# A change to a kernel

A Trainium2 kernel in Tile. Each change is traced through the code before it is run; then its result is given, and at the end why.

## The inputs

From the reference program:

~~~python
D_MODEL = 2048
BATCH = 1
SEQ = 256
DEPTH = 1
GRID_W = 64
GM_GROUPS = 8
GM_HEAD = 128
GM_WIDTH = GM_GROUPS * GM_HEAD
CHUNK = 128
NA_HEADS = 16
NA_HEAD_DIM = 64
NA_WIDTH = NA_HEADS * NA_HEAD_DIM
NA_KR = 8
NA_KC = 16
N_BRANCH = 2
IN_COLS = 2 * GM_WIDTH + 3 * NA_WIDTH + N_BRANCH * D_MODEL
D_FF = 5504
CONV_W = 3
RMS_EPS = 1e-6
LN_EPS = 1e-5
NEG_INF = -1e30
kernel_name = "hybrid_gmlp_natten_convffn_encoder"
_drawn_inputs = setup_inputs
def setup_inputs(seed: int = 0) -> dict:
    key = jax.random.key(seed)
    ks = jax.random.split(key, 17)
    f32 = jnp.float32
    n = lambda k, s: jax.random.normal(k, s, f32)
    return {
        "x": n(ks[0], (BATCH, SEQ, D_MODEL)),
        "norm_mix": 1.0 + 0.1 * n(ks[1], (DEPTH, D_MODEL)),
        "w_in": n(ks[2], (DEPTH, D_MODEL, IN_COLS)) * D_MODEL ** -0.5,
        "gm_ln_g": 1.0 + 0.1 * n(ks[3], (DEPTH, GM_WIDTH)),
        "gm_ln_b": 0.01 * n(ks[4], (DEPTH, GM_WIDTH)),
        "gm_w_s": n(ks[5], (DEPTH, GM_GROUPS, CHUNK, CHUNK)) * CHUNK ** -0.5,
        "gm_b_s": 1.0 + 0.1 * n(ks[6], (DEPTH, GM_GROUPS, CHUNK)),
        "na_rpb": 0.5 * n(ks[7], (DEPTH, NA_HEADS, 2 * NA_KR - 1, 2 * NA_KC - 1)),
        "w_branch": n(ks[8], (DEPTH, GM_WIDTH + NA_WIDTH, D_MODEL)) * GM_WIDTH ** -0.5,
        "w_out": n(ks[9], (DEPTH, D_MODEL, D_MODEL)) * D_MODEL ** -0.5,
        "norm_ffn": 1.0 + 0.1 * n(ks[10], (DEPTH, D_MODEL)),
        "w_up": n(ks[11], (DEPTH, D_MODEL, 2 * D_FF)) * D_MODEL ** -0.5,
        "conv_k": n(ks[12], (DEPTH, CONV_W, 2 * D_FF)) * CONV_W ** -0.5,
        "conv_b": 0.01 * n(ks[13], (DEPTH, 2 * D_FF)),
        "w_down": n(ks[14], (DEPTH, D_FF, D_MODEL)) * D_FF ** -0.5,
        "norm_final": 1.0 + 0.1 * n(ks[15], (D_MODEL,)),
    }
def setup_inputs(seed=0):
    import zlib
    import numpy as np
    out = dict(_drawn_inputs(seed))
    spreads = {}
    factors = {'gm_ln_b': 8.0, 'conv_b': 8.0}
    for name, (base, spread) in spreads.items():
        noise = np.random.default_rng([zlib.crc32(name.encode()), seed]).standard_normal(out[name].shape)
        drawn = base * np.exp(spread * noise) if base else spread * noise
        out[name] = __import__('jax').numpy.asarray(drawn.astype(out[name].dtype))
    for name, factor in factors.items():
        out[name] = (out[name] * factor).astype(out[name].dtype)
    return out
~~~

## The kernel

This version passes the check below. Parts that the changes do not touch are left out, as marked.

~~~python
from contextlib import ExitStack
import concourse.bass as bass
import concourse.tile as tile
from concourse import mybir
from concourse._compat import with_exitstack
from concourse.masks import make_identity
F32 = mybir.dt.float32
BF16 = mybir.dt.bfloat16
F32R = mybir.dt.float32r
AF = mybir.ActivationFunctionType
OP = mybir.AluOpType
AX = mybir.AxisListType
PSUM = bass.MemoryType.PSUM
T = 256
D = 2048
NT = T // 128
KD = D // 128
GMW = 1024
GMG = 8
HEADS = 16
NAW = 1024
DFF = 5504
NF = DFF // 128
IN_COLS = 2 * GMW + 3 * NAW + 2 * D
U0, V0, Q0, K0, VA0, GA0, GB0 = 0, 1024, 2048, 3072, 4096, 5120, 7168
RPB_R, RPB_C = 15, 31
NEG = -1e30
ROWS = T // 64
NBLK = 4
WIN = 32
WIN0 = (0, 8, 24, 32)
HPG = 4
RUN = (ROWS - 1) * RPB_C + WIN
RMS_EPS = 1e-6
LN_EPS = 1e-5
LOAD_AHEAD = 5
SPLIT_AHEAD = 3
WAKE = 9
V_QUADS, V_ORDER = ((5,), (0, 1, 6, 7, 8, 9, 10, 11, 12, 13, 2, 3, 4, 5, 14, 15))
VA_QUADS, VA_ORDER = ((2, 4, 6), (6, 7, 0, 1, 2, 3, 10, 11, 4, 5, 14, 15, 12, 13, 8, 9))
X_TURN = ((0, 0), (3, 1), (4, 2), (5, 3), (1, 4), (2, 5), (6, 6), (7, 9))
SPLIT_TO = (2, 4, 4, 7, 8, 8, 11, 12, 12)
STATS_AT, NORM_AT, LN_AT, LATE_AT, ATTN_AT = ((7, 8, 10, 11, 13, 14, 15, 16), 17, 31, 33, 2)
LOAD_ROWS, LOAD_WS, LOAD_LN, LOAD_LATE = ((8, 11, 14, 17), 30, (24, 26, 28), 20)
GELU_AT = (21, 18)
X_SUMS = ((1, 5, 6), (2, 12, 13), (6, 18, 19))
GATE_KEPT, GATE_MADE = (1, 2, 6), (0, 3, 4)
GATE_QUADS = ((0, 1, 2, 4, 5, 6),) * 2
GATE_ORDER = ((2, 3, 0, 1, 4, 5, 10, 11, 12, 13, 6, 7, 8, 9, 14, 15), (8, 9, 6, 7, 12, 13, 14, 15, 2, 3, 0, 1, 4, 5, 10, 11))
GATE_SPLIT = ({0: (2, 4, 3), 3: (1, 2, 1)}, {3: (2, 2, 2), 0: (4, 2, 1)})
GATE_TILES = (0, 1, 2, 0, 1, 2, 2, 1, 0)
GATE_FIRST = (40, (44, 46, 48, 48), (49, 51))
GATE_JOB = (3, (6, 6, 7, 7), (9, 12))
GATE_SUMS = ((0, 38, 40, "y4", "y5"), (3, 39, 40, "y6", "y7"))
GATE_LATE, Y_LATE, TURN_LATE = 7, 44, 2
KEEP_AT = (22, 25, 29)
OUT_PAIRS = (0, 1, 2, 3, 4)
OUT_SUMS = (1, 3, 6, 9, 13)
OUT_QUADS = ((1, 2, 3, 4, 5),) * 2
OUT_ORDER = ((10, 11, 0, 1, 6, 7, 2, 3, 8, 9, 4, 5, 12, 13, 14, 15),) * 2
OUT_SET = 3
OUT_JOB = (10, (15, 15, 15, 15), (17, 20))
OUT_SPLIT = ({3: (16, 14), 4: (5, 5)}, {3: (12, 10), 4: (12, 10)})
TURN_X2 = (13, 1)
# ... lines 65 to 77 stand in the diff
@with_exitstack
def trunk_kernel(ctx, tc, x, x_t, vecs, w_in, ln_g, ln_b, w_st, b_s, rpb, w_branch, w_out, w_up, w_down,
                 norm_final, out):
    nc = tc.nc
    ctx.enter_context(tc.manual_schedule())
    def pool(name, side="left", bufs=1, space=None):
        kw = {} if space is None else {"space": space}
        st = ExitStack()
        p = st.enter_context(tc.tile_pool(name=name, bufs=bufs, side=side, reuse_waits="tile", **kw))
        return p, st
    def keep(name, side="left", bufs=1, space=None):
        p, st = pool(name, side, bufs, space)
        ctx.push(st)
        return p
    psum = keep("psum", bufs=8, space=PSUM)
    const = keep("const")
    wpool = keep("weights")
    tmp = keep("tmp")
    hpool = keep("hT")
    turns, turns_st = pool("turns")
    turns = {"p": turns}
    ypool, y_st = pool("yT", "right")
    junk = tmp.tile([128, 512], F32, name="junk")
    def bank():
        return psum.tile([128, 512], F32, name="bank")
    pieces = []
    def plan(src, row0, nk, blocks):
        first = len(pieces)
        for k in range(0, nk, 2):
            pieces.append((src, row0 + k * 128, min(2, nk - k), blocks, 128 * src.shape[-1]))
        return first
    def plan_wide(src, row0, order, c0):
        first = len(pieces)
        for k in order:
            pieces.append((src, row0 + k * 128, 2, (c0, 512, 1, 0), 512))
        return first
    raw, split_t = {}, {}
    whole, units, halved = {}, {}, set()
    n_loaded = [0]
    n_split = [0]
    def load_to(n):
        while n_loaded[0] < min(n, len(pieces)):
            i = n_loaded[0]
            n_loaded[0] += 1
            if i in preload:
                for f in preload[i]:
                    f()
            src, r0, kn, (c0, cn, nb, cs), step = pieces[i]
            if i in halved:
                kn = 1
            w = wpool.tile([128, 2, 512], F32, name="wraw", bufs=LOAD_AHEAD)
            ld = src.shape[-1]
            if i == 0:
                for k in range(kn):
                    nc.sync.dma_start(w[:, k, :cn], src[r0:r0 + 128, c0 + k * step:c0 + k * step + cn])
            elif nb == 1:
                nc.sync.dma_start(
                    w[:, :kn, :cn],
                    bass.AP(tensor=src.tensor, offset=src.offset + r0 * ld + c0,
                            ap=[[ld, 128], [step, kn], [1, cn]]))
            else:
                for b in range(nb):
                    nc.sync.dma_start(
                        w[:, :kn, b * cn:(b + 1) * cn],
                        bass.AP(tensor=src.tensor, offset=src.offset + r0 * ld + c0 + b * cs,
                                ap=[[ld, 128], [step, kn], [1, cn]]))
            raw[i] = w
            if i in whole:
                whole[i] = w
    def split_to(n):
        while n_split[0] < min(n, len(pieces)):
            i = n_split[0]
            n_split[0] += 1
            src, r0, kn, (c0, cn, nb, cs), step = pieces[i]
            w = raw.pop(i)
            if i == len(pieces) - 1:
                h, l = (ff["twice"].tile([128, 2, 512], F32R, name=n) for n in ("h13", "l13"))
            else:
                h = wpool.tile([128, 2, 512], F32R, name="whi", bufs=SPLIT_AHEAD + 1)
                l = wpool.tile([128, 2, 512], F32R, name="wlo", bufs=SPLIT_AHEAD + 1)
# ... lines 158 to 175 left out
    def at(i, f):
        tasks.setdefault(i, []).append(f)
# ... lines 178 to 230 left out
    def run_group(g, by_block=0):
# ... lines 232 to 235 left out
        for i in range(n0, n1 - by_block):
            begin(i)
            h, l = split_t.pop(i)
            if ps is None:
# ... lines 240 to 280 left out
    def sum_acts_at(i, j, box, pair, room, name, early=False):
# ... lines 282 to 316 left out
    def weight_sums(i, box, room, halves=False):
# ... lines 318 to 340 left out
    def run_wide(g, tail=0):
# ... lines 342 to 357 left out
        for i in range(n0, n1 - tail):
            begin(i)
            q, r = divmod(i - n0, 2)
            if C is None and q in quads:
                c = [bank() for _ in range(8)]
                P, C = [c[0], c[3], c[5], c[4]], [c[1:3], c[6:]]
            elif C is None:
# ... lines 365 to 373 left out
            if r == 0:
                if P is None:
# ... lines 376 to 461 left out
    def split_pair(p, dsts, gs):
        for kk in range(2):
            nc.scalar.activation(dsts[kk][:, 0, :], p[:, kk * T:(kk + 1) * T], AF.Copy,
                                 scale=1.0 if gs is None else gs[:, kk:kk + 1])
        for kk in range(2):
            hi, lo, v = dsts[kk][:, 0, :].bitcast(F32), dsts[kk][:, 1, :], p[:, kk * T:(kk + 1) * T]
            if gs is None:
# ... lines 469 to 496 left out
    def open_y():
# ... lines 498 to 505 left out
        at(Y_LATE, rest)
# ... lines 507 to 536 left out
    def ln_stats():
# ... lines 538 to 544 left out
        box = {}
        def squares(t):
            for c in range(2):
                nc.scalar.activation(junk, gm_pool["v"][t][:, c * 512:(c + 1) * 512], AF.Square,
                                     bias=nm[:, t:t + 1], accum_out=s4[:, t, c:c + 1])
# ... lines 550 to 553 left out
        def normal(t):
            v = gm_pool["v"][t]
            nc.scalar.activation(v, v, AF.Identity, scale=box["r"][:, t:t + 1], bias=nr[:, t:t + 1])
# ... lines 557 to 606 left out
    at_pool = {}
    def ev_va_sums(P, i):
        def go():
            va = at_pool["va"] = [first_room(n, F32) for n in ("t13", "t24")]
            at_pool["va4"] = [[v[:, c] for c in range(2)] for v in va]
            post_sums(P, at_pool["va4"], junk)
        at(i + 1, go)
    def ev_va(ps, i):
        add_sums(ps, at_pool["va4"])
        va = at_pool["va"]
# ... lines 617 to 619 left out
        def windows(r):
            for b in range(NBLK):
                c0 = (r % 2) * 64 + WIN0[b]
                nc.gpsimd.dma_start(at_pool["v"][r * WIN:(r + 1) * WIN, b, :],
# ... lines 624 to 632 left out
    def ev_qk(j):
        def done(ps, i):
# ... lines 635 to 638 left out
            def spread():
                rb = st1["rb"]
                q = at_pool["p"].tile([128, 2, T], F32, name="qp")
# ... lines 642 to 645 left out
                at_pool["qk", j] = (q, a)
# ... lines 647 to 649 left out
    def bias_start(i, g):
        A = at_pool["p"]
        runs = []
        def load(b, r):
# ... lines 654 to 661 left out
        def keep_window(b):
            t, half = divmod(b, 2)
            own = slice(half * 64, (half + 1) * 64)
            bias = at_pool["bias", g][own, t]
# ... lines 666 to 670 left out
            def select(dst, src, n, side):
                sign, base, k0, k1 = side
                nc.gpsimd.affine_select(out=dst[:, :, k0:k1], in_=src[:, :, k0:k1] if src is dst else src,
                                        pattern=[[0, n], [4 * sign, k1 - k0]], compare_op=OP.is_ge, fill=NEG,
                                        base=base + 4 * sign * k0, channel_multiplier=sign)
            for h in range(HPG):
                run = runs[t][own, h]
                select(bias[:, 2 * (h % 2) + h // 2].rearrange("p (i k) -> p i k", k=WIN),
                       bass.AP(tensor=run.tensor, offset=run.offset, ap=[run.ap[0], [RPB_C, ROWS], [1, WIN]]),
                       ROWS, sides[0])
            m = bias.rearrange("p h (i k) -> p (h i) k", k=WIN)
            select(m, m, HPG * ROWS, sides[1])
        def mask(t):
            if t == 0:
                at_pool["bias", g] = A.tile([128, NT, HPG, 128], F32, name="bias")
            for b in (2 * t, 2 * t + 1):
                keep_window(b)
        for n in range(NBLK * ROWS):
            at(i + n // 4, lambda n=n: load(*divmod(n, ROWS)))
        for t in range(NT):
            at(i + 6 + t, lambda t=t: mask(t))
    def attend(j, i):
        A = at_pool["p"]
        box = {}
        last = HEADS // 4 - 1
        def scores():
            q, a = at_pool.pop(("qk", j))
# ... lines 698 to 708 left out
            sc = A.tile([128, 2, NT, 256], F32, name="sc")
            bias = at_pool["bias", j].rearrange("p t (s m) n -> p s t (m n)", s=2)
            for s in range(2):
                nc.vector.scalar_tensor_tensor(sc[:, s], pp[s].rearrange("p (t n) -> p t n", t=NT), 0.125,
                                               bias[:, s], op0=OP.mult, op1=OP.add)
            mx = const.tile([128, 8], F32, name="mx", bufs=2)
            sm = const.tile([128, 8], F32, name="sm", bufs=2)
            w = sc.rearrange("p s t (m n) -> p (s t m) n", m=2)
# ... lines 717 to 720 left out
        def soft(ns):
            w, mx, sm = box["p"], box["mx"], box["sm"]
            for n in ns:
                nc.scalar.activation(w[:, n], w[:, n], AF.Exp, bias=mx[:, n:n + 1], accum_out=sm[:, n:n + 1])
# ... lines 725 to 738 left out
        def apply():
            pT = box["pT"]
            pp = bank()
            for m in range(2):
                for b in range(NBLK):
                    for s in range(2):
                        h, q = 4 * j + 2 * m + s, (b % 2) * 64
                        nc.tensor.matmul(pp[s * 64:(s + 1) * 64, m * T + b * 64:m * T + (b + 1) * 64],
                                         at_pool["v"][:, b, h * 64:(h + 1) * 64],
                                         pT[:, 4 * s + 2 * (b // 2) + m, q:q + 64],
                                         start=True, stop=True, skip_group_check=True)
            at_pool["done"] = at_pool.get("done", 0) + 2
# ... lines 751 to 754 left out
        def point():
            if j > 1:
                at_pool["apply", j - 2]()
            if j:
                at_pool["turn", j - 1]()
            scores()
        def behind():
            at_pool["apply", j - 1]()
            turn()
        at_pool["turn", j], at_pool["apply", j] = turn, apply
# ... lines 765 to 801 left out
    def ev_branch(br, j):
        def done(ps, i):
# ... lines 804 to 806 left out
            if br == 1:
# ... lines 808 to 813 left out
                at(i + 1 if j == 3 else g_m2[0][1] + TURN_LATE if j == 1 else i + 2, lambda: turn_m(j))
# ... lines 815 to 905 left out
    def ev_up(f0, nb):
        def done(ps, i):
# ... lines 908 to 916 left out
            def conv(b):
                c = []
                for u, ch in ((a[b], f0 + b), (a[n + b], NF + f0 + b)):
                    nc.vector.tensor_mul(u, u, rs["rb"])
                    v = ff["p"].tile([128, T], F32, name="tc", bufs=4)
                    nc.scalar.activation(v, u, AF.Identity, scale=ck[:, 1, ch:ch + 1], bias=ck[:, 3, ch:ch + 1])
# ... lines 923 to 929 left out
            def gate(b, g, v):
# ... lines 931 to 934 left out
                if b and (f0 // 2 in ff["kept"] or f0 // 2 in DOWN_LATE):
# ... lines 936 to 940 left out
            def sums_split():
                w = own["w"]
                if f0 // 2 in DOWN_LATE:
# ... lines 944 to 964 left out
    def square_columns(t, j, v=None):
        nc.scalar.activation(junk, columns_of(t, j) if v is None else v, AF.Square, accum_out=fin["ss"][:, t, j:j + 1])
# ... lines 967 to 969 left out
    def ev_down(ps, i):
# ... lines 971 to 976 left out
        def columns(j):
            for t in range(NT):
                at(i + SCALE_AT[2 * j + t], lambda t=t: scale_columns(t, j))
            at(i + SCALE_AT[2 * j + 1] + 3, fin["load"])
# ... lines 981 to 987 left out
    def finish(ps, t, c):
# ... lines 989 to 1012 left out
        nc.scalar.activation(q, ss, AF.Sqrt, scale=1.0 / D, bias=pt)
# ... lines 1014 to 1020 left out
        def scale(c0, c1, u=None):
            w = v[:, c0:c1]
            nc.vector.tensor_scalar(w, w if u is None else u, both, None, op0=OP.mult)
# ... lines 1024 to 1043 left out
    w_br, w_o, w_u, w_d = w_branch[0], w_out[0], w_up[0], w_down[0]
# ... lines 1045 to 1073 left out
    g_kept, x_kept = {}, {}
# ... lines 1075 to 1084 left out
    def kept_sums(pair, box):
        held = [s for p, s in gate_held.values() if p == pair]
# ... lines 1087 to 1091 left out
        o = sums_room(f"s{n}", F32R)
        nc.sync.dma_start(o.bitcast(F32), x_kept[pair])
        box["s"] = sums_of(o)
        gate_held[n] = pair, box["s"]
    g_gw = [wide(w_in2, 0, GATE_ORDER[br], (GA0, GB0)[br] + 1024, xt, GATE_QUADS[br], sums_room,
                 (ev_gate_sums(br), ev_gate_wide(br)), stored=kept_sums, lead=(2, 4)[br], behind=((), (0,))[br],
                 split=(GATE_SPLIT[br], split_read(g_kept, br, lambda pair, name: sums_room("k" + name, F32R), nc.sync)))
            for br in range(2)]
    g_m2 = [g_branch(br, j) for j in (2, 3) for br in range(2)]
    out_room = {n: f"h{m}" for m, n in enumerate(("s0", "s1", "s2", "s3", "h13", "l13", "h24", "l24"))}
    def out_sums_room(name, dt):
        if name in ("s0", "s1", "s2", "s3"):
            return hpool.tile([128, 2, 512], dt, name=out_room[name])
        return sums_room("l24" if name == "f" else name, dt)
    def split_ahead(src, kept, room, high, queue, pair, g, c0, load_at, adds, splits, later, raw=None, last=False):
        box = {}
        def load():
            w = box["w"] = (at_pool[raw] if raw else room()).tile([128, 4, 512], F32, name="tw")
            ld = src.shape[-1]
            queue.dma_start(w, bass.AP(tensor=src.tensor, offset=src.offset + pair * 256 * ld + c0,
                                           ap=[[ld, 128], [128 * ld, 2], [1, 1024]]))
        def add(d, a, b):
            w = box["w"]
            nc.vector.tensor_add(w[:, d], w[:, a], w[:, b])
        def split(c):
            w = box["w"][:, c:c + 2]
            h = box[c] = room().tile([128, 2, 512], F32R, name=high(c))
            nc.scalar.activation(h, w, AF.Copy)
            nc.vector.tensor_sub(w.bitcast(F32R), w, h.bitcast(F32))
        def write(c, n):
            for dst, v in zip(kept[pair, g][n], (box[c].bitcast(F32), box["w"][:, c:c + 2])):
                queue.dma_start(dst, v)
        at(load_at, load)
        for i, (d, a, b) in zip(adds, ((0, 0, 1), (1, 1, 3), (3, 0, 3), (2, 2, 3))):
            if last:
                at(i - 1, lambda i=i, d=d, a=a, b=b: at(i, lambda: add(d, a, b)))
            else:
                at(i, lambda d=d, a=a, b=b: add(d, a, b))
        for i, c, name in zip(splits, (0, 2), ("13", "24")):
            at(i, lambda c=c: split(c))
            at(i + later, lambda c=c, name=name: write(c, name))
    def split_rows(name, pair, g):
        return {m: [dram.tile([128, 2, 512], F32, name=f"{name}_{h}{m}_{pair}_{g}") for h in "hl"]
                for m in ("13", "24")}
    def out_split_tile(pair, name):
        if pair == OUT_SET:
            return hpool.tile([128, 2, 512], F32R, name=out_room[name])
        return rs["twice"].tile([128, 2, 512], F32R, name=name)
    t_kept = {}
    g_o = [wide(w_o, 0, OUT_ORDER[g], g * 1024, lambda k: mg["mT"][k], OUT_QUADS[g], sums_room,
                (ev_sums(2 * g, sums_room), ev_out(g)), m_sums, split=(OUT_SPLIT[g], split_read(t_kept, g, out_split_tile)), late=g == 0) for g in range(2)]
    dram = keep("dram", space=bass.MemoryType.DRAM)
    for n, (pair, g) in enumerate((pair, g) for g in range(2) for pair in OUT_SPLIT[g]):
        t_kept[pair, g] = split_rows("out", pair, g)
        i = g_at[2 * n][1]
        split_ahead(w_o, t_kept, lambda: at_pool["jobs"], lambda c: f"th{c}", nc.sync, pair, g, g * 1024, i + OUT_JOB[0], [i + a for a in OUT_JOB[1]],
                    [i + a for a in OUT_JOB[2]], 4, last=True)
    for n, (pair, br) in enumerate((pair, br) for br in range(2) for pair in GATE_SPLIT[br]):
        g_kept[pair, br] = split_rows("gate", pair, br)
        i, (a, b, c) = (g_at[2 * n][1], GATE_JOB) if n else (0, GATE_FIRST)
        split_ahead(w_in2, g_kept, lambda: at_pool["jobs"],
                    lambda c: f"th{c}", nc.sync, pair, br, (GA0, GB0)[br] + 1024, i + a, [i + k for k in b],
                    [i + k for k in c], 3, "jobs2" if n else "jobs")
    def keep_sums(q):
        nc.gpsimd.dma_start(x_kept[q], first_sums[2 * q]["tile"].bitcast(F32))
    for n, q in enumerate(GATE_KEPT):
        at(KEEP_AT[n], lambda q=q: keep_sums(q))
    for q in GATE_KEPT + GATE_MADE:
        x_kept[q] = dram.tile([128, 2, 512], F32, name=f"xsums{q}")
    def sums_job(q, i, j, tiles):
        box = {}
        def sums():
            w, box["o"] = tiles()
            box["w"], a = w, x_pairs[q]
            f = w[:, 0].rearrange("p (k t) -> p k t", k=2)
            nc.vector.tensor_add(f, a[:, :, 0, :].bitcast(F32), a[:, :, 1, :].bitcast(F32))
            act_blocks(w[:, 1], *(f[:, k, t * 128:(t + 1) * 128] for k in range(2) for t in range(2)))
        def split():
            w, o = box["w"], box["o"]
            nc.scalar.activation(o[:, 0], w[:, 1], AF.Copy)
            nc.vector.tensor_sub(o[:, 1], w[:, 1], o[:, 0].bitcast(F32))
        at(i, sums)
        at(j, split)
        at(j + 2, lambda: nc.gpsimd.dma_start(x_kept[q], box["o"].bitcast(F32)))
    def in_y(names):
        return [ypool.tile([128, 2, 512], dt, name=n) for n, dt in zip(names, (F32, F32R))]
    def in_jobs():
        t = at_pool["jobs2"].tile([128, 4, 512], F32, name="tw")
        return t[:, :2], t[:, 2:].bitcast(F32R)
    for q, i, j, w, o in GATE_SUMS:
        sums_job(q, i, j, lambda w=w, o=o: in_y((w, o)))
    sums_job(GATE_MADE[-1], g_at[8][1] + GATE_LATE, g_at[8][1] + GATE_LATE + 1, in_jobs)
    for n, q in enumerate(OUT_PAIRS):
        i = g_m2[0][1] + OUT_SUMS[n]
        at(i, lambda n=n, q=q: turned_sums(q, m_sums[2 * q]))
        at(i + 1, lambda n=n, q=q: act_sums_split(m_sums[2 * q], out_sums_room, f"s{n}"))
    g_up = []
    for f in range(0, NF, 2):
        nb = min(2, NF - f)
        g_up.append(stationary(w_u, 0, KD, f * 128, nb * 128, 2, DFF, lambda k: rs["h", k], ev_up(f, nb)))
    h_room = {n: f"h{i}" for i, n in enumerate(("t13", "t24", "h13", "h24", "l13", "l24", "s0", "s1"))}
    def down_room(name, dt):
        return hpool.tile([128, 2, 512], dt, name=h_room[name])
    def freed(pair):
        return ff["ap"][pair].rearrange("p a b t -> p a (b t)")
    def stored(pair, box):
        if pair in DOWN_LATE:
            o = freed(DOWN_LATE[pair][0])
            nc.gpsimd.dma_start(o.bitcast(F32), ff["late"][pair])
            box["s"] = sums_of(o)
            return
        first = "turn" not in ff
        n = ff["turn"] = -1 if first else (ff["turn"] + 1) % 3
        if first:
            o = three(down_room("l24", F32R))
        elif n == 2:
            o = ff["third"].tile([128, 2, 384], F32R, name="s2")
        else:
            o = three(down_room(f"s{n}", F32R))
        nc.gpsimd.dma_start(o.bitcast(F32), ff["kept"][pair])
        box["s"] = [(o[:, 0, n * 128:(n + 1) * 128], o[:, 1, n * 128:(n + 1) * 128]) for n in range(3)]
        box["s"].append((fourth(pair, 0), fourth(pair, 1)))
    def down_split_tile(pair, name):
        if pair in DOWN_LATE:
            return freed(DOWN_LATE[pair][1 + ("h13", "l13", "h24", "l24").index(name)])
        return ff["twice"].tile([128, 2, 512], F32R, name=name)
    d_kept = {}
    def down_order(g):
        kept = list(DOWN_ORDER if g else DOWN_PAIRS)
        free = [p for p in range(NF // 2) if p not in kept]
        pairs = [(kept if q in DOWN_QUADS[g] else free).pop(0) for q in range(NF // 2)]
        return tuple(2 * p + kk for p in pairs for kk in range(2)) + (NF - 1,)
    g_dn = [wide(w_d, 0, down_order(g), g * 1024, lambda k: ff["a"][k], DOWN_QUADS[g], down_room,
                 (ev_sums(2 * g, down_room), ev_down if g == 0 else finish), stored=stored,
                 ahead={p: n[0] for p, n in DOWN_LEADS[g].items()},
                 split=({p: DOWN_LEADS[g].get(p, (6, 6)) for p in (*DOWN_SPLIT, *(DOWN_LATE if g else ()))}, split_read(d_kept, g, down_split_tile))) for g in range(2)]
    ff["late"] = {p: dram.tile([128, 2, 512], F32, name=f"sums{p}") for p in DOWN_LATE}
    ff["kept"] = {p: dram.tile([128, 2, 384], F32, name=f"sums{p}") for p in DOWN_PAIRS}
    for p, turn in zip(DOWN_SPLIT, DOWN_JOBS):
        for g in range(2):
            d_kept[p, g] = split_rows("down", p, g)
            i = g_up[turn[g]][1]
            split_ahead(w_d, d_kept, lambda: ff["more"], lambda c: "so", nc.gpsimd, p, g, g * 1024, i, range(i + 6, i + 10), (i + 10, i + 12), 0)
    for p, group, (load, *rest), later in LATE_JOBS:
        d_kept[p, 1] = split_rows("down", p, 1)
        i = g_at[group][1]
        split_ahead(w_d, d_kept, lambda: at_pool["jobs"], lambda c: f"th{c}", nc.gpsimd, p, 1, 1024, i + load,
                    [i + k for k in rest[:4]], [i + k for k in rest[4:]], later, raw="jobs2")
    first_chunk = X_TURN[1][0]
    preload[2] = [lambda: load_xt(2 * first_chunk, 1)]
    preload[3] = [lambda: load_xt(2 * first_chunk + 1, 1)]
    for n, (c, _) in enumerate(X_TURN[2:]):
        preload.setdefault(n + 4, []).append(lambda c=c: load_xt(2 * c, 2))
    for n, i in enumerate(LOAD_ROWS):
        preload.setdefault(i, []).append(lambda n=n: load_x(512 * n, 512))
    at(0, lambda: x_split(0))
    at(0, lambda: split_to(1))
    at(1, lambda: x_split(2 * first_chunk))
    at(1, lambda: split_to(3))
    at(1, lambda: x_split(2 * first_chunk + 1))
    for c, i in X_TURN[2:]:
        at(i, lambda c=c: x_chunk(c))
    def x_stats(c, t):
        nc.scalar.activation(junk, xs[:, t, c * 512:(c + 1) * 512], AF.Square, accum_out=xsq[:, t, c:c + 1])
    for n, i in enumerate(STATS_AT):
        at(i, lambda n=n: x_stats(*divmod(n, 2)))
    at(NORM_AT, x_norm)
    at(LATE_AT, lambda: st1.__setitem__("rb", bcast_cols(st1["r"])))
    G, G_st = pool("gmlp", "right")
    gm_pool["p"] = G
    gm_pool["wsT"] = G.tile([128, GMG, 128], F32, name="wsT")
    gm_pool["g"] = G.tile([128, GMW], F32, name="lng")
    gm_pool["b"] = G.tile([128, GMW], F32, name="lnb")
    gm_pool["bs"] = G.tile([128, GMG, 128], F32, name="bsb")
    preload[LOAD_WS] = [load_ws]
    for n, (dst, src) in enumerate(((gm_pool["g"], ln_g), (gm_pool["b"], ln_b),
                                    (gm_pool["bs"].rearrange("p a b -> p (a b)"), b_s))):
        preload[LOAD_LN[n]] = [lambda dst=dst, src=src: nc.sync.dma_start(
            dst, bass.AP(tensor=src.tensor, offset=src.offset, ap=[[0, 128], [1, GMW]]))]
    preload.setdefault(LOAD_LATE, []).append(load_late)
    def open_attn():
        xin_st.close()
        A, at_pool["st"] = pool("attn")
        at_pool["p"] = A
        at_pool["v"] = A.tile([128, NBLK, NAW], F32, name="vw")
        bias_start(g_u[1][1] + 2, 0)
        at_pool["jobs"], at_pool["jobs_st"] = pool("jobs")
    at(g_u[0][1] + ATTN_AT, open_attn)
    run_wide(g_v)
    run_wide(g_va)
    for g in g_u:
        run_group(g)
    run_group(g_at[0])
    G_st.close()
    at_pool["jobs2"], jobs2_st = pool("jobs2")
    mg["p"], mg_st = pool("merge", "right")
    mg["fp"], f_st = pool("turned", "right")
    for g in g_at[1:]:
        run_group(g)
    run_group(g_m[0])
    assert at_pool["done"] == HEADS // 2
    jobs2_st.close()
    at_pool["jobs_st"].close()
    at_pool["st"].close()
    turns_st.close()
    open_m(0)
    s_room["p"], s_st = pool("sums")
    for g in g_m[1:]:
        run_group(g)
    for g in g_gw:
        run_wide(g)
    s_st.close()
    open_m(1)
    s_room["p"], s_room["st"] = pool("sums")
    for g in g_m2:
        run_group(g)
    rs["ss"] = const.tile([128, NT, 4], F32, name="ss_2")
    def open_x2():
        f_st.close()
        mg_st.close()
        y_st.close()
        xp, xp_st = pool("x2", "right")
        ctx.push(xp_st)
        rs["x2"] = xp.tile([128, NT, D], F32, name="x2")
        rs["twice"], rs["twice_st"] = pool("twice")
        for j in range(4):
            at(g_o[0][1] + (2 if j < 2 else 9), lambda j=j: load_residual(j))
    at(g_o[0][1] + 2, open_x2)
    for g in g_o:
        run_wide(g)
# ... lines 1322 to 1358 left out
    fin["load"] = load_fin
# ... lines 1360 to 1395 left out
~~~

## The check

Each version is built for the chip and then run in the instruction-level simulator with its race detector on. The run must end, and the outputs must be finite and agree with the reference within bounds. A version can fail by a data race, a semaphore race, a deadlock, NaN or inf, wrong values, a read of memory that it has not written, or a refusal by the build. The simulator fills memory that was never written with NaN and refuses most reads of bytes that still belong to an earlier tile. Tile gives a tile its slot at its first write; tiles of one tag take their slots in the order in which the code first writes them, while other ready work may be reordered; a deadlock over slots is found when the kernel is built.

## Change 1, to the kernel above

~~~diff
--- before.py
+++ after.py
@@ -65,13 +65,13 @@
 Y_GAP = 224
 PAD = 16
 DOWN_PAIRS = (2, 3, 5, 6, 7, 9, 10, 11, 13, 14, 15, 16, 17, 18)
-DOWN_QUADS = ((1, 3, 5, 6, 7, 9, 10, 11, 13, 14, 15, 17, 18, 19), (1, 2, 4, 5, 6, 8, 9, 10, 12, 13, 14, 15, 16, 17, 18))
-DOWN_ORDER = (2, 3, 5, 6, 7, 9, 10, 11, 13, 14, 15, 12, 16, 17, 18)
-DOWN_LATE = {12: (0, 2, 3, 1, 5)}
-LATE_JOBS = ((12, 0, (8, 10, 10, 11, 11, 12, 13), 0),)
+DOWN_QUADS = ((1, 3, 5, 6, 7, 9, 10, 11, 13, 14, 15, 17, 18, 19), (1, 2, 4, 5, 6, 8, 9, 10, 11, 12, 13, 14, 15, 16, 17, 18))
+DOWN_ORDER = (2, 3, 5, 6, 7, 9, 10, 11, 8, 13, 14, 15, 12, 16, 17, 18)
+DOWN_LATE = {8: (0, 2, 3, 1, 5), 12: (6, 7, 4, 9, 10)}
+LATE_JOBS = ((12, 0, (8, 10, 10, 11, 11, 12, 13), 0), (8, 8, (1, 3, 4, 4, 5, 6, 8), 2))
 DOWN_SPLIT = (2, 6, 10, 14, 17)
 DOWN_JOBS = ((0, 2), (4, 6), (8, 10), (12, 14), (16, 18))
-DOWN_LEADS = ({2: (4, 16, 16), 3: (5,), 5: (8,), 6: (7, 8, 8)}, {12: (6, 14, 10)})
+DOWN_LEADS = ({2: (4, 16, 16), 3: (5,), 5: (8,), 6: (7, 8, 8)}, {8: (6, 14, 6), 12: (6, 14, 6)})
 TWICE_AT = -15
 SCALE_AT = (14, 15, 22, 23)
 FIN_AT = 36
~~~

### Trace

1. The hunk, line by line.
 - `DOWN_QUADS[1]` gains position 11.
 - `DOWN_ORDER` gains pair 8 between 11 and 13.
 - `DOWN_LATE` gains pair 8 with activation buffers 0, 2, 3, 1, 5. Pair 12 moves to buffers 6, 7, 4, 9, 10.
 - `LATE_JOBS` gains `(8, 8, (1, 3, 4, 4, 5, 6, 8), 2)`, touching pool `jobs2` tag `tw`, pool `jobs` tags `th0` and `th2`, and DRAM `down_*_8_1`.
 - `DOWN_LEADS[1]` gives pairs 8 and 12 the leads (6, 14, 6).

2. Does the second down group still have a complete order? `NF // 2` is 21. `kept` now has 16 entries and `DOWN_QUADS[1]` has 16. The free pairs are 0, 1, 4, 19, 20 and the free positions are 0, 3, 7, 19, 20. The order is 0,2,3,1,5,6,7,4,9,10,11,8,13,14,15,12,16,17,18,19,20, then chunk 42. Every pair appears once.

3. Are the reused activation buffers consumed before they are overwritten? `q, r = divmod(i - n0, 2)` gives two pieces per pair. Pair 8 sits at q=11, offset 22. Taking the leads as pieces, its h13/l13 load falls at offset 8, into pairs 2 and 3, which were used at q=1 and 2 (offsets 2 to 5). Its sums and h24/l24 load at 16, into pairs 0, 1, 5, used by offset 9. Pair 12 sits at q=15, offset 30. Its h13/l13 load at 16, into pairs 7 and 4, used at 12 to 15. The rest load at 24, into 6, 9, 10, used by 19. The nearest case is pair 4, one piece away. The exact use of leads is in omitted lines; the printed positions show no overlap.

4. Who writes the stored data for pair 8? `ff["late"]` makes a DRAM tile for each key of `DOWN_LATE`, and `ev_up` tests `f0 // 2 in DOWN_LATE`; its body is omitted. `d_kept[8, 1]` comes from the `LATE_JOBS` loop. Keys and shapes [128, 2, 512] agree.

5. The new job's timing, with B = `g_at[8][1]`. `i + load` gives the load at B+1. `rest[:4]` gives adds at B+3, B+4, B+4, B+5. `rest[4:]` gives `split(0)` at B+6 and `split(2)` at B+8. `later` = 2 gives writes at B+8 and B+10. The raw tile is `at_pool["jobs2"].tile([128, 4, 512], F32, name="tw")`, since `raw="jobs2"`. The pool was opened with the default `bufs=1`, so there is one `tw` slot.

6. Is the slot free at B+1? The previous users are pair 12 (load at `g_at[0][1]`+8, last write +13) and the gate jobs. The gate jobs start at `g_at[2]`, `g_at[4]` and `g_at[6]` +3 and write last at +12+3 = +15. With eight pieces per group (KD = 16, two per piece), +15 after `g_at[6]` is B-1. The load at B+1 follows, so this side closes.

7. Is the slot left alone until B+10? Another line uses it: `sums_job(GATE_MADE[-1], g_at[8][1] + GATE_LATE, g_at[8][1] + GATE_LATE + 1, in_jobs)`, with `GATE_LATE` = 7. `in_jobs` calls `at_pool["jobs2"].tile([128, 4, 512], F32, name="tw")`. At B+7 `sums()` runs `nc.vector.tensor_add(f, ...)` with `f` in `w[:, 0]`, the first write of that new `tw` tile.

8. Which accesses of the pair 8 tile come after B+7? At B+8, `split(2)` runs `nc.scalar.activation(h, w, AF.Copy)` and `nc.vector.tensor_sub(w.bitcast(F32R), w, h.bitcast(F32))` on blocks 2 and 3. Also at B+8, `write(0)` has the DMA read blocks 0 and 1. At B+10, `write(2)` reads blocks 2 and 3. The old tile is live through B+10.

9. Could the two coexist or be reordered? Same pool, same tag and one slot exclude coexistence. The new tile's `tensor_add` must wait until every access of the old tile is finished, the B+8 `tensor_sub` included. Both are VectorE instructions, and the Trainium skill's PSUM page says ScalarE, VectorE and GpSimd queues are strict FIFO. Under `tc.manual_schedule()` the add is issued first, so the subtraction stands behind it. The add waits for the subtraction, and the subtraction cannot start before the add: a cycle. Before the change this slot had no user between B-1 and B+7.

10. Pool closing: `jobs2_st.close()` follows `g_m[0]`. Both the existing sums job and the new job make their last DMA at B+10, so the change does not move the end.

11. Weighing: order, keys and buffer positions of the down group close. The `tw` overlap from B+7 to B+10 rests on printed constants and is met on every schedule. The forecast is a slot deadlock reported while the kernel is built, ahead of any stale-read outcome.

Verdict before the run: it deadlocks (chance of passing: 5 in 100).

### Result

The version deadlocked.

~~~text
DeadlockException: Deadlock detected!
Tile tw_3906 (needed by I-3907, InstTensorTensor from kernel.py::1167) is waiting for a slot of tag 'tw' (without tag= or offset=, a tile's tag is its name) of pool 'jobs2' (bufs=1); all of that tag's slots are held by tw_3725.
Tile wraw_4030 (needed by I-4031, InstDMACopy from kernel.py::134) is waiting for a slot of tag 'wraw' (without tag= or offset=, a tile's tag is its name) of pool 'weights' (bufs=5); all of that tag's slots are held by wraw_3900, wraw_3926, wraw_3955, wraw_3973, wraw_3994.
If the tiles on a line above must be live at the same time, raise bufs= for their tag or give some of them another tag.
  line 1391, in kernel: with _tile.TileContext(nc) as tc:
~~~

## Trying a fix

Steps 7 to 9 found this fault. The message's tw_3906, needed by the tensor add I-3907, is the tile of the sums job at B+7, and tw_3725, which holds the only slot of `jobs2`, is pair 8's raw tile. The wraw_4030 line, with all five slots held, likely follows from the stopped engines. A repair can give the two users of `tw` disjoint spans before `jobs2` closes; running the sums job first keeps the last DMA at B+10.

~~~diff
--- before.py
+++ after.py
@@ -53,5 +53,5 @@
 GATE_JOB = (3, (6, 6, 7, 7), (9, 12))
 GATE_SUMS = ((0, 38, 40, "y4", "y5"), (3, 39, 40, "y6", "y7"))
-GATE_LATE, Y_LATE, TURN_LATE = 7, 44, 2
+GATE_LATE, Y_LATE, TURN_LATE = 0, 44, 2
 KEEP_AT = (22, 25, 29)
 OUT_PAIRS = (0, 1, 2, 3, 4)
@@ -69,5 +69,5 @@
 DOWN_ORDER = (2, 3, 5, 6, 7, 9, 10, 11, 8, 13, 14, 15, 12, 16, 17, 18)
 DOWN_LATE = {8: (0, 2, 3, 1, 5), 12: (6, 7, 4, 9, 10)}
-LATE_JOBS = ((12, 0, (8, 10, 10, 11, 11, 12, 13), 0), (8, 8, (1, 3, 4, 4, 5, 6, 8), 2))
+LATE_JOBS = ((12, 0, (8, 10, 10, 11, 11, 12, 13), 0), (8, 8, (3, 5, 6, 6, 7, 7, 8), 2))
 DOWN_SPLIT = (2, 6, 10, 14, 17)
 DOWN_JOBS = ((0, 2), (4, 6), (8, 10), (12, 14), (16, 18))
~~~

The last gate job's write stands at B-1, the sums job uses `tw` from B to its DMA at B+3, and pair 8's load, registered later, follows there. Its writes end at B+10 as before. In `jobs`, the last output job writes out `th0` at B+5 and `th2` at B+8, before the new splits at B+7 and B+8. Remaining risks are left-out lines of the down group and the readiness of `x_pairs[4]` at B; both seem modest. Chance of passing: 76 in 100.

The patched version passed the check.

The run confirms that the build finds a slot order and that the check passes; the patched version was not run on a chip. The patch cures the fault and keeps the whole pair 8 change. It gives up the gap between the gate write at B-1 and the sums, now at B, and the slot changes hands again at B+3, by order of registration. The run tested both lines together. The printed code shows no other place to mend.

## Why change 1 failed

The rule comes from the message and the code: a one-slot tag cannot pass to a new tile while the old tile has accesses that stand behind the new tile's first write in an engine's order fixed by `tc.manual_schedule()`. Before the change, the last gate write at B-1 left the slot free until B+7, and the sums job was its only user from there until `jobs2` closed.

On a chip. The build stops while the instructions are being ordered, so no program exists and nothing reaches a chip.

The trace in hindsight. The forecast was right. Steps 5 to 9 decided it, and they hold. Step 3 rested on left-out lines for the meaning of the leads, as it said; step 4 rested on the omitted body of `ev_up`; step 6's spacing assumes consecutive eight-piece groups. Step 9 took the effect of `tc.manual_schedule()` as given, which the message bears out. The trace did not check `th0` and `th2` against `OUT_JOB`. There `th2` is read by a write at B+8, registered before the new `split(2)` at B+8, so the order closes. The patched version keeps that `split(2)` at B+8, and it keeps the leads and positions of steps 2 and 3; it passed.

To carry over. When a timed job is added that borrows a one-slot tag, list the load, splits and last write of every job on that tag in the same time base, including tiles requested through helpers such as `in_jobs`, and check that no first write falls inside another job's span.
